# A change to a kernel

A Trainium2 kernel in Tile. Each change is traced through the code before it is run; then its result is given, and at the end why.

## The inputs

From the reference program:

~~~python
D_MODEL = 1024
BATCH = 1
SEQ = 512
DEPTH = 2
GRID_W = 64
ROPE_THETA = 10000.0
Q_BLOCK = 128
EPS = 1e-6
N_MIXERS = 2
N_MEM = 256
MEM_HEADS = 4
MEM_HEAD_DIM = 128
MEM_W = MEM_HEADS * MEM_HEAD_DIM
MLA_HEADS = 8
MLA_Q_RANK = 384
MLA_KV_RANK = 256
MLA_NOPE = 128
MLA_ROPE = 64
MLA_V = 128
MLA_IN_W = MLA_Q_RANK + MLA_KV_RANK + MLA_ROPE
GQA_HEADS = 8
GQA_KV_HEADS = 2
GQA_HEAD_DIM = 128
GQA_Q_W = GQA_HEADS * GQA_HEAD_DIM
GQA_KV_W = GQA_KV_HEADS * GQA_HEAD_DIM
GQA_IN_W = GQA_Q_W + 2 * GQA_KV_W
MIX_W = MLA_HEADS * MLA_V + MEM_W
D_FF = -(-8 * D_MODEL // (3 * 256)) * 256
kernel_name = "hybrid_mla_gqa_memory_encoder"
_drawn_inputs = setup_inputs
def setup_inputs(seed: int = 0) -> dict:
    key = jax.random.key(seed)
    ks = iter(jax.random.split(key, 32))
    n_mla = (DEPTH + 1) // 2
    n_gqa = DEPTH // 2
    def w(shape, fan_in):
        return jax.random.normal(next(ks), shape, jnp.float32) * (fan_in ** -0.5)
    def gain(shape):
        return 1.0 + 0.05 * jax.random.normal(next(ks), shape, jnp.float32)
    return {
        "x": jax.random.normal(next(ks), (BATCH, SEQ, D_MODEL), jnp.float32),
        "mem": jax.random.normal(next(ks), (BATCH, N_MEM, D_MODEL), jnp.float32),
        "mem_norm": gain((D_MODEL,)),
        "norm_mix": gain((DEPTH, D_MODEL)),
        "norm_ffn": gain((DEPTH, D_MODEL)),
        "w_out": w((DEPTH, MIX_W, D_MODEL), MIX_W),
        "w_mem_kv": w((DEPTH, D_MODEL, 2 * MEM_W), D_MODEL),
        "memq_norm": gain((DEPTH, MEM_HEAD_DIM)),
        "memk_norm": gain((DEPTH, MEM_HEAD_DIM)),
        "w_gate_up": w((DEPTH, D_MODEL, 2 * D_FF), D_MODEL),
        "w_down": w((DEPTH, D_FF, D_MODEL), D_FF),
        "mla_w_in": w((n_mla, D_MODEL, MLA_IN_W + MEM_W), D_MODEL),
        "mla_q_a_norm": gain((n_mla, MLA_Q_RANK)),
        "mla_w_q_b": w((n_mla, MLA_Q_RANK, MLA_HEADS * (MLA_NOPE + MLA_ROPE)), MLA_Q_RANK),
        "mla_kv_a_norm": gain((n_mla, MLA_KV_RANK)),
        "mla_w_kv_b": w((n_mla, MLA_KV_RANK, MLA_HEADS * (MLA_NOPE + MLA_V)), MLA_KV_RANK),
        "mla_q_norm": gain((n_mla, MLA_NOPE + MLA_ROPE)),
        "mla_k_norm": gain((n_mla, MLA_NOPE + MLA_ROPE)),
        "gqa_w_in": w((n_gqa, D_MODEL, GQA_IN_W + MEM_W), D_MODEL),
        "gqa_q_norm": gain((n_gqa, GQA_HEAD_DIM)),
        "gqa_k_norm": gain((n_gqa, GQA_HEAD_DIM)),
    }
def setup_inputs(seed=0):
    import zlib
    import numpy as np
    out = dict(_drawn_inputs(seed))
    spreads = {}
    factors = {'mem_norm': 8.0,
     'norm_mix': 5.588,
     'memq_norm': 8.0,
     'memk_norm': 8.0,
     'mla_q_a_norm': 8.0,
     'mla_kv_a_norm': 8.0,
     'mla_q_norm': 8.0,
     'mla_k_norm': 8.0,
     'gqa_q_norm': 8.0,
     'gqa_k_norm': 8.0}
    for name, (base, spread) in spreads.items():
        noise = np.random.default_rng([zlib.crc32(name.encode()), seed]).standard_normal(out[name].shape)
        drawn = base * np.exp(spread * noise) if base else spread * noise
        out[name] = __import__('jax').numpy.asarray(drawn.astype(out[name].dtype))
    for name, factor in factors.items():
        out[name] = (out[name] * factor).astype(out[name].dtype)
    return out
~~~

## The kernel

This version passes the check below. Parts that the changes do not touch are left out, as marked.

~~~python
import math
from contextlib import ExitStack
import numpy as np
import concourse.bass as bass
import concourse.tile as tile
from concourse import mybir
from concourse.masks import make_identity
from concourse._compat import with_exitstack
F32 = mybir.dt.float32
F32R = mybir.dt.float32r
I32 = mybir.dt.int32
AF = mybir.ActivationFunctionType
ALU = mybir.AluOpType
AX = mybir.AxisListType
P = 128
S = 512
D = 1024
NK = D // P
NM = 256
DFF = 2816
NF = DFF // P
EPS = 1e-6
GRID_W = 64
THETA = 10000.0
CFG = dict(last=2.5, mid=3, mgap=3, mdel=7, warm=9, npre=(3, 3), pre=(6, 5), WC=512, mm=3, sc=3, tp=2, norm='VA', G=33, T=9,
           W=7, WH=6, WF=3, RF=3, PR=4, delay=12, ssq='AV', ahead=1, gtag=('sc', 'mm', 'mm', 'mm'), LA=3, wlos='V',
           wloa='V', wlof='V', wlod='V', scl='V', rm='V', rad='V', hi='A', rawe='A', LW=2, tadd='V',
           r=(0.534, 0.925, 0.95, 5, 1.124, 0.86, 1.362))
G_MEM = 0
G_MIX = 8
G_FFN = 24
G_MEMQ = 40
G_MEMK = 42
G_QN = 44
G_KN = 45
G_QA = 46
G_KVA = 49
G_COLS = 51
@with_exitstack
def encoder_kernel(ctx: ExitStack, tc: tile.TileContext, a: dict, out: bass.AP):
    nc = tc.nc
    V, A, PE, GP = nc.vector, nc.scalar, nc.tensor, nc.gpsimd
    cp = ctx.enter_context(tc.tile_pool(name="cp", bufs=1))
    gp_ = ctx.enter_context(tc.tile_pool(name="gp", bufs=CFG["G"]))
    wpool = []
    def weight_pool(wide):
        if wpool:
            wpool[0][0].__exit__(None, None, None)
        guard = tc.tile_pool(name=nm("wp"), bufs=CFG["WF" if wide else "WH"], reuse_waits="tile")
        wpool[:] = [(guard, guard.__enter__(), 1024 if wide else CFG["WC"])]
    def wtile(dt, tag, bufs=None):
        return wpool[0][1].tile([P, wpool[0][2]], dt, tag=tag, name=nm(tag), **({"bufs": bufs} if bufs else {}))
    tp_ = ctx.enter_context(tc.tile_pool(name="tp", bufs=CFG["T"]))
    sp = ctx.enter_context(tc.tile_pool(name="sp", bufs=4))
    ps = ctx.enter_context(tc.tile_pool(name="ps", bufs=3, space=bass.MemoryType.PSUM))
    uid = [0]
    def nm(s):
        uid[0] += 1
        return f"{s}_{uid[0]}"
    def g4(shape=(P, 1024), dt=F32R, name="g"):
        return gp_.tile(list(shape), dt, tag="G", name=nm(name))
    def pair(dt=F32R, n=512, name="g"):
        t = g4((P, 2, 512), dt, name)
        return t[:, 0, :n], t[:, 1, :n]
    halves = {}
    def gt(shape=(P, 512), dt=F32R, kind=""):
        h = halves.pop((dt, kind), None)
        if h is None:
            h, halves[dt, kind] = pair(dt)
        if len(shape) == 2:
            return h[:, : shape[1]]
        if len(shape) == 3:
            return h.rearrange("p (a b) -> p a b", a=shape[1])
        return h.rearrange("p (a b c) -> p a b c", a=shape[1], b=shape[2])
    def tt(shape=(P, 512), dt=F32):
        return tp_.tile(list(shape), dt, tag="T", name=nm("t"))
    def pr():
        return tp_.tile([P, 512], F32, tag="pr", name=nm("pr"), bufs=CFG["PR"])
    def bank(tag):
        return ps.tile([P, 512], F32, tag=tag, name=nm(tag), bufs=CFG[tag])
    def small(n, tag, dt=F32, bufs=4):
        return sp.tile([P, 1 if n == 1 else 16], dt, tag=tag, name=nm(tag), bufs=bufs)[:, :n]
    def f(ap):
        return ap.bitcast(F32)
    sp.tile([P, 16], F32, tag="pad", name="pad", bufs=1)
# ... lines 86 to 89 left out
    junk = cp.tile([P, 32], F32, tag="junk", name="junk")
# ... lines 91 to 94 left out
    ident = cp.tile([P, P], F32, tag="ident", name="ident")
    make_identity(nc, ident)
    ones = cp.tile([P, 1], F32, tag="ones", name="ones")
    GP.memset(ones, 1.0)
    gains = cp.tile([P, G_COLS], F32, tag="gains", name="gains")
    nc.sync.dma_start(gains, a["gains"])
    def gcol(i):
        return gains[:, i : i + 1]
    def mm3(out, lh, rh, start, stop, skip=False):
        (lhi, llo), (rhi, rlo) = lh, rh
        PE.matmul(out, lhi, rhi, start=start, stop=False, skip_group_check=skip)
        PE.matmul(out, lhi, rlo, start=False, stop=False, skip_group_check=skip)
        PE.matmul(out, llo, rhi, start=False, stop=stop, skip_group_check=skip)
    cnt = {}
    def eng(kind):
        c = cnt.get(kind, 0)
        cnt[kind] = c + 1
        p = CFG[kind]
        return p[c % len(p)]
    phase = ["s"]
    def wsplit(raw, n, kind, neg=False):
        hi, lo = wtile(F32R, "whi"), wtile(F32R, "wlo")
        if neg:
            A.mul(hi[:, :n], raw, -1.0)
            V.scalar_tensor_tensor(lo[:, :n], raw, -1.0, f(hi[:, :n]), ALU.mult, ALU.subtract)
            return hi, lo
        A.copy(hi[:, :n], raw)
        (V if eng(kind) == "V" else GP).tensor_sub(lo[:, :n], raw, f(hi[:, :n]))
        return hi, lo
    nraw = [0]
    def load_raw(src, n):
        if wpool[0][2] == 1024:
            nraw[0] += 1
            raw = wtile(F32, "raw", CFG["RF"]) if nraw[0] % 2 and CFG["RF"] else g4(dt=F32, name="raw")
        else:
            raw = wtile(F32, "raw", CFG["W"])
        nc.sync.dma_start(raw[:, :n], src)
        return raw
    def load_w(src, n):
        return wsplit(load_raw(src, n)[:, :n], n, "wlo" + phase[0])
    def w_units(src, unit):
        n = src.shape[1] // unit
        per = max(1, wpool[0][2] // unit)
        nch = -(-n // per)
        u = 0
        for c in range(nch):
            m = (n - u + nch - c - 1) // (nch - c)
            w = load_w(src[:, u * unit : (u + m) * unit], m * unit)
            for j in range(m):
                yield wcols(w, j * unit, (j + 1) * unit)
            u += m
    def wcols(w, a0, a1):
        return w[0][:, a0:a1], w[1][:, a0:a1]
# ... lines 148 to 162 left out
    def token_rstd(ssq, n, d, tag):
        v = small(n, "rv")
        V.tensor_scalar(v, ssq, 1.0 / d, EPS, ALU.mult, ALU.add)
        y = rsqrt(v, n)
        r = small(2 * n, tag, bufs=1)
        V.tensor_copy(r[:, :n], y)
        V.tensor_mul(r[:, n:], y, y)
        return r[:, :n], r[:, n:]
    def head_scale(ssq, nt, nh, d, r, r2, tag="hs", bufs=3):
        n = nt * nh
        v = small(n, "rv")
# ... lines 174 to 181 left out
        V.tensor_mul(
            o.rearrange("p (t h) -> p t h", t=nt),
            y.rearrange("p (t h) -> p t h", t=nt),
            r.unsqueeze(2).to_broadcast([P, nt, nh]),
        )
        return o
    def head_ssq(dst, srcs, nh, d):
        q = tp_.tile([P, 512], F32, tag="sqw", name=nm("sqw"), bufs=2)
        c = 0
        for x in srcs:
            n = x.shape[-1]
            A.activation(q[:, c : c + n], x, AF.Square)
            c += n
        V.tensor_reduce(dst, q[:, :c].rearrange("p (h d) -> p h d", h=nh), AX.X, ALU.add)
    def split_gain(dst, src, g):
        if eng("hi") == "A":
            A.mul(dst[0], src, g)
        else:
            V.tensor_scalar_mul(dst[0], src, g)
        V.scalar_tensor_tensor(dst[1], src, g, f(dst[0]), ALU.mult, ALU.subtract)
    def split(dst, src):
        A.copy(dst[0], src)
        V.tensor_sub(dst[1], src, f(dst[0]))
    def acc_sq(acc, src, first):
        if first:
            A.activation(acc, src, AF.Square)
        else:
            s = tt()
            A.activation(s[:, : acc.shape[1]], src, AF.Square)
            V.tensor_add(acc, acc, s[:, : acc.shape[1]])
    def col_sums(dst, acc, nt):
        for t in range(nt):
            PE.matmul(dst[:, t : t + 1], acc[:, t * P : (t + 1) * P], ones, start=True, stop=True)
    def merge(*streams):
        live = [[off, i, g, w, False] for i, (g, w, off) in enumerate(streams)]
        now = 0.0
        while live:
            live.sort(key=lambda e: (e[0], e[1]))
            for e in list(live):
# ... lines 221 to 224 left out
                if c is not None:
                    now = max(now, e[0])
                    e[0] = (now if e[4] else e[0]) + c * e[3]
                    e[4] = False
                    break
                e[4] = True
            else:
                raise RuntimeError("streams wait for each other")
    def pipe(stages, delay=None):
        pend, mid = iter(()), []
        def small_steps(n):
            for _ in range(min(n, len(mid))):
                mid.pop(0)()
        for st in stages:
            head, tail = st[0], st[-1]
            c = 0.0
            for x in head:
                yield x
                small_steps(CFG["mid"])
                c += x or 0.0
                if c >= (delay or CFG["delay"]):
                    small_steps(len(mid))
                    y = next(pend, None)
                    if y is not None:
                        yield y
            small_steps(len(mid))
            yield from pend
            pend = tail
            mid = st[1] if len(st) == 3 else []
        if mid:
            small_steps(len(mid))
            yield CFG["last"]
        yield from pend
    def run(g):
        for _ in g:
            pass
    def tsl(x, t):
        return x[0][:, t * P : (t + 1) * P], x[1][:, t * P : (t + 1) * P]
    def w_early(src, n):
        ws = []
        for i in range(n):
            raw, hi, lo = tt(), tt(dt=F32R), tt(dt=F32R)
            nc.sync.dma_start(raw, src[:, i * 512 : (i + 1) * 512])
            split((hi, lo), raw)
            ws.append((hi, lo))
        return ws
    def k_outer(outs, acts, src, ncols, tags, pre=()):
        outs += [bank(tg)[:, :ncols] for tg in tags]
        nk = len(acts)
        rest = w_units(src[:, len(pre) * ncols :], ncols)
        for k in range(nk):
            w = pre[k] if k < len(pre) else next(rest)
            for t in range(4):
                mm3(outs[t], tsl(acts[k], t), w, k == 0, k == nk - 1)
            yield 12 * ncols / 2370
    TAGS4 = ["mm", "mm", "mm", "sc"]
    def transposes(dst, srcs):
        for i, s in enumerate(srcs):
            PE.transpose(dst[:, i * P : (i + 1) * P], s, ident)
    def rope(src, ct, st, nh, d, out):
        e = d // 4
        m1 = tt()[:, : nh * d]
        m2 = tt()[:, : nh * d]
        e1 = GP if eng("rm") == "P" else V
        e2 = GP if eng("rad") == "P" else V
        e1.tensor_mul(m1.rearrange("p (h d) -> p h d", h=nh), src.rearrange("p (h d) -> p h d", h=nh),
                     ct.unsqueeze(1).to_broadcast([P, nh, d]))
        s5 = src.rearrange("p (h a f e) -> p h a f e", h=nh, a=2, f=2)
        m5 = m2.rearrange("p (h a f e) -> p h a f e", h=nh, a=2, f=2)
        s4 = st.rearrange("p (a f e) -> p a f e", a=2, f=2)
        for i in range(2):
            V.tensor_mul(m5[:, :, :, i, :], s5[:, :, :, 1 - i, :],
                         s4[:, :, i, :].unsqueeze(1).to_broadcast([P, nh, 2, e]))
        if out is None:
            e2.tensor_add(m1, m1, m2)
            return m1
        m1, m2 = [m.rearrange("p (h d) -> p h d", h=nh).unsqueeze(2).to_broadcast([P, nh, 2, d]) for m in (m1, m2)]
        e2.tensor_add(out.rearrange("p (h c d) -> p h c d", h=nh, c=2), m1, m2)
    def rope_tables(cs, rows, row0, d, ntab):
        t_cs = gt((P, 2, 4, d), F32) if 8 * d <= 512 else None
        if t_cs is None:
            t_c, t_s = [x.rearrange("p (t d) -> p t d", t=4) for x in pair(F32)]
        else:
            t_c, t_s = t_cs[:, 0], t_cs[:, 1]
# ... lines 309 to 322 left out
        return out
    def bc_heads(ap, nh, d):
        return ap.unsqueeze(2).to_broadcast([P, nh, d])
    def scaled(src, hs, nh, d, x=None):
        x = tt()[:, : nh * d] if x is None else x
        e = GP if eng("scl") == "P" and src is x else V
        e.tensor_mul(x.rearrange("p (h d) -> p h d", h=nh), src.rearrange("p (h d) -> p h d", h=nh),
                     bc_heads(hs, nh, d))
        return x
    def raw_copy(src, n):
        x = tt()[:, :n]
        (A.copy if eng("rawe") == "A" else V.tensor_copy)(x, src)
        return x
    def heads_T(res, xs, cols, g, ntok=4):
        for c in cols:
            tb = bank("tp")
            transposes(tb, [x[:, c : c + P] for x in xs])
            q = pair()
            if g is None:
                split(q, tb)
            else:
                split_gain(q, tb, g)
            res.append(q)
            yield 0.5
    def proj2(outs, ws, acts, t, n, tag):
        b = bank(tag)[:, :n]
        for k, w in enumerate(ws):
            mm3(b, tsl(acts[k], t), w, k == 0, k == len(ws) - 1)
        outs.append(b)
    def flat_scale(x, hs, d):
        n = hs.shape[1]
        x3 = x.rearrange("p (h d) -> p h d", h=n)
        (GP if eng("scl") == "P" else V).tensor_mul(x3, x3, bc_heads(hs, n, d))
    ncnt = [0]
    def norm(p, rs):
        e = CFG["norm"][ncnt[0] % len(CFG["norm"])]
        ncnt[0] += 1
        if e == "V":
            V.tensor_scalar_mul(p, p, rs)
        elif e == "A":
            A.mul(p, p, rs)
        else:
            GP.tensor_mul(p, p, rs.to_broadcast(list(p.shape)))
    def softmax_p(sc, n, scale_ap):
        negm = small(1, "negm", bufs=6)
        V.tensor_reduce(negm, sc, AX.X, ALU.max, negate=True)
# ... lines 369 to 403 left out
        def __init__(self, key, q, ready, get, otag):
            self.key, self.q, self.ready, self.get, self.otag = key, q, ready, get, otag
        def front(self):
            passes, vt, scales, out = self.get()
            q = self.q
            sc = bank("sc")
            for i, (lq, rk) in enumerate(passes):
                PE.matmul(sc, lq[:, q * P : (q + 1) * P], rk, start=i == 0, stop=i == len(passes) - 1)
            self.p = softmax_p(sc, S, None if scales is None else scales[q])
            return 0.22 * len(passes)
        def turn(self):
            half, j = divmod(self.q, 2)
            if j == 0:
                self.pt[self.key, half] = [g4((P, 4, 256), name="pt") for _ in range(2)]
            pt = self.pt[self.key, half]
            tb = bank("tp")
            transposes(tb, [self.p[:, k * P : (k + 1) * P] for k in range(4)])
            split((pt[0][:, :, j * P : (j + 1) * P], pt[1][:, :, j * P : (j + 1) * P]),
                  tb.rearrange("p (k q) -> p k q", k=4))
            return 0.5
# ... lines 424 to 440 left out
        def __init__(self, key, half, ready, get, otag):
            self.key, self.half, self.ready, self.get, self.otag = key, half, ready, get, otag
# ... lines 443 to 463 left out
        def turn(self):
            tb = bank("tp")
            tb4 = tb.rearrange("p (k j q) -> p k j q", k=2, j=2)
            for j in range(2):
                for k in range(2):
                    PE.transpose(tb4[:, k, j, :], self.p[j][:, k * P : (k + 1) * P], ident)
            pt = [x.rearrange("p (k q) -> p k q", k=2) for x in pair()]
            split(pt, tb.rearrange("p (k q) -> p k q", k=2))
            self.pt = pt
            return 0.5
        def back(self):
            q, kt, vt, scales, out = self.get()
            half, pt = self.half, self.pt
            if half == 0:
                self.o[self.key] = bank(self.otag)
            o = self.o[self.key]
            for k in range(2):
                mm3(o[:, half * 256 : (half + 1) * 256], vt[k], (pt[0][:, k, :], pt[1][:, k, :]), k == 0, k == 1)
            if half == 1:
                split(out, o)
            return 0.7
    def hd(v, h):
        return v[0][:, h * P : (h + 1) * P], v[1][:, h * P : (h + 1) * P]
# ... lines 487 to 510 left out
        def k_head():
            outs = []
            yield from mem_part(l, 0, outs, hm)
            xs.extend(raw_copy(o, 512) for o in outs)
            ssq = small(8, "ssqm")
            for t in range(2):
                head_ssq(ssq[:, 4 * t : 4 * t + 4], [xs[t]], 4, P)
            ssqs.append(ssq)
# ... lines 519 to 537 left out
        def v_head():
            outs = []
            yield from mem_part(l, 1, outs, hm)
            for t in range(2):
                v = pair()
                split_gain(v, outs[t], r_mem[0][:, t : t + 1])
                vts.append(v)
        return [(k_head(), k_tail()), (v_head(), iter(()))]
    OTAG = ("mm", "mm", "mm", "sc")
    def out_block(bs, ts, acts, kp, w, first, last):
        for t in ts:
            for j in range(2):
                mm3(bs[t], tsl(acts[2 * kp + j], t), w[j], first and j == 0, last and j == 1)
            yield 1.36
    def out_prefix(l, acts, banks, pre, n, tag, ready):
        while not ready():
            yield None
        banks += [bank(tag) for _ in range(n)]
        for kp in range(3):
            yield from out_block(banks, range(n), acts, kp, list(w_units(a["w_out"][l, 0, kp], 512)), kp == 0, False)
        pre.append(w_early(a["w_out"][l, 0, 3], 2))
        while (l, 7) not in fin:
            yield None
        weight_pool(True)
        pre.append(list(w_units(a["w_out"][l, 0, 4], 512)))
    def x_T(X, k):
        tb = bank("tp")
        transposes(tb, [X[t][:, k * P : (k + 1) * P] for t in range(4)])
        return tb
    def add_x(X, c, bs, sq, ts=range(4), neg=False):
        for t in ts:
            xc = X[t][:, c * 512 : (c + 1) * 512]
            if neg:
                V.tensor_sub(xc, xc, bs[t])
            else:
                V.tensor_add(xc, bs[t], xc)
            A.activation(tt(), xc, AF.Square, accum_out=sq[:, 4 * c + t : 4 * c + t + 1])
    def w_out(l, acts, banks, pre, X, g0, first, early):
        sq = small(8, f"sq{l}", bufs=1)
        R = [[g4((P, 2, 512), F32, "hr") for _ in range(2)] for _ in range(2)]
        rows = [[[r[:, :, h * 256 : (h + 1) * 256] for r in R[c]] for h in range(2)] for c in range(2)]
        tmp = {}
        def scale_rows(c):
            for k in range(4):
                A.mul(R[c][k // 2][:, k % 2], x_T(X, 4 * c + k), gcol(g0 + 4 * c + k))
        def operand(src):
            res = []
            for i in range(2):
                o = g4((P, 2, 2, 256), name="op")
                split((o[:, 0], o[:, 1]), src[i])
                res.append(o)
            return res
        def sums(x, y, op):
            o = g4((P, 2, 2, 256), F32, "hs")
            o = [o[:, i] for i in range(2)]
            for i in range(2):
                op(o[i], x[i], y[i])
            return o
        def neg_sum(o, x, y):
            V.scalar_tensor_tensor(o, x, -1.0, y, ALU.mult, ALU.subtract)
        def get(name):
# ... lines 599 to 614 left out
            return operand(sums(tmp["S2"], a12, neg_sum))
        n = len(banks)
        steps = [(0, kp, range(4)) for kp in range(3, 6)]
        for kp in range(6):
            steps.append((1, kp, range(4)))
            if kp < 3:
                steps.append((0, kp, range(n, 4)))
        ws = list(pre)
        bs = [banks + [bank(OTAG[t]) for t in range(n, 4)], None]
        for i, (c, kp, ts) in enumerate(steps):
            for c2, kp2, _ in steps[len(ws) : i + 1 + CFG["LW"]]:
                ws.append(list(w_units(a["w_out"][l, c2, kp2], 512)))
            if i == 0 and l == 0:
                for t in range(4):
                    X[t] = g4(dt=F32, name="x")
                    nc.sync.dma_start(X[t], a["x"][t])
            if c == 1 and kp == 0:
                bs[1] = [bank(x) for x in ("sc", "sc", "mm", "mm")]
            if i + CFG["LW"] >= len(steps):
                early(get)
            for t in ts:
                late = c == 0 and t >= n
                run(out_block(bs[c], [t], acts, kp, ws[i], kp == (3 if late else 0), kp == (2 if late else 5)))
            if (c, kp) == (0, 5):
                add_x(X, 0, bs[0], sq, range(n))
            elif (c, kp) == (0, 2):
                add_x(X, 0, bs[0], sq, range(n, 4))
            elif (c, kp) == (1, 3):
                scale_rows(0)
                first()
        add_x(X, 1, bs[1], sq, range(4))
        def stats():
            tot = small(4, "sqt")
            V.tensor_add(tot, sq[:, :4], sq[:, 4:])
            r, nr = token_rstd(tot, 4, D, f"rf{l}")
            V.tensor_scalar_mul(nr, r, -1.0)
            return r, nr
        return stats
    PROD = ["P1", "P7", "P2", "P5", "P6", "P4", "P3"]
    AOP = dict(P1="A11", P7="S3", P2="A12", P5="S1", P6="S2", P4="A22", P3="S4")
    def ffn(l, X, acts, banks, pre, g0, emit):
        phase[0] = "f"
        NG, KS = 6, 4
        raws = {}
        ops = {}
        AT = {}
        def width(g):
            return 512 if g < 5 else 256
        def ntile(g):
            return 2 if g < 5 else 1
        def w_src(g, q):
            return [a["w_gu"][l, g, q, i] for i in range(2)] if g < 5 else [a["w_gl"][l, q]]
        def load_q(g, q):
            if g < NG and (g, q) not in raws:
                raws[g, q] = [load_raw(x, 1024) for x in w_src(g, q)]
        def dma_add(g, q, by, i):
            GP.dma_start(raws[g, q][i], w_src(g, by)[i], accum_op=ALU.add)
        def prep(g, p, i):
            b11, b12, b21, b22 = [raws[g, q][i] if (g, q) in raws else None for q in range(4)]
            if p == "P7":
                if g > 0:
                    V.tensor_add(b12, b12, b22)
                src = b12
            elif p in ("P1", "P5"):
                src = b11
            elif p == "P2":
                src = b21
            elif p == "P6":
                V.tensor_add(b11, b11, b22)
                src = b11
            elif p == "P4":
                V.tensor_add(b11, b11, b21)
                src = b11
            else:
                src = b22
            w = wsplit(src, 1024, "wlof")
            if p == "P1":
                dma_add(g, 0, 1, i)
            return w
        steps = [(g, p, i) for g in range(NG) for p in PROD for i in range(ntile(g))]
        steps += [("d", p, i) for p in PROD for i in range(4)] + [("d", c, k) for c in (1, 0) for k in range(2 * KS, NF // 2)]
        ready = {}
        nprep = [0]
        def ahead(n):
            while nprep[0] < min(n, len(steps)):
                g, p, i = steps[nprep[0]]
                if g == NG - 1 and p in ("P6", "P4"):
                    down_loads(p)
                if g == "d":
                    ready[g, p, i] = prep_down(p, i)
                    nprep[0] += 1
                    continue
                if g == i == 0:
                    ops[p] = getop[0](AOP[p])
                if i == 0:
                    for q in {"P1": [1, 3], "P7": [2]}.get(p, []):
                        load_q(g, q)
                    if p == "P6":
                        load_q(g + 1, 0)
                    if p == "P3":
                        load_q(g + 1, 1)
                ready[g, p, i] = prep(g, p, i)
                nprep[0] += 1
        getop = [None]
        def early(get):
            if getop[0] is None:
                getop[0] = get
                ahead(1)
            else:
                ahead(2)
        def first():
            load_q(0, 0)
            load_q(0, 1)
            for i in range(2):
                dma_add(0, 1, 3, i)
        stats = w_out(l, acts, banks, pre, X, g0, first, early)
        st = {}
        def two():
            return [tt() for _ in range(2)]
        def act_T(g, act):
            n = width(g)
            for j in range(n // P):
                fb = 4 * g + j
                if fb % 2 == 0:
                    AT[fb // 2] = g4((P, 2, 512), F32, "at")
                tb = bank("tp")
                transposes(tb, [act[t][:, j * P : (j + 1) * P] for t in range(4)])
                A.copy(AT[fb // 2][:, fb % 2], tb)
        def post(g, p):
            n = width(g)
            if p == "P1":
                st["p1"] = two()
                for t in range(2):
                    A.copy(st["p1"][t][:, :n], st["A"][t])
            elif p == "P7":
                st["p7"] = two()
                for t in range(2):
                    A.copy(st["p7"][t][:, :n], st["B"][t])
            elif p == "P2":
                st["gs"] = [pr(), pr()]
                for t in range(2):
                    A.activation(st["gs"][t][:, :n], st["A"][t], AF.Silu, scale=r[0][:, t : t + 1])
            elif p == "P5":
                st["p5"] = two()
                for t in range(2):
                    V.tensor_add(st["p5"][t][:, :n], st["C"][t], st["p7"][t][:, :n])
            elif p == "P6":
                for t in range(2):
                    w, z = st["p1"][t][:, :n], st["p5"][t][:, :n]
                    V.tensor_add(w, st["D"][t], w)
                    V.tensor_add(z, z, w)
            elif p == "P4":
                for t in range(2):
                    w, z, q = [st[x][t][:, :n] for x in ("p1", "p5", "p7")]
                    V.tensor_add(q, st["B"][t], w)
                    A.activation(q, q, AF.Silu, scale=r[0][:, 2 + t : 3 + t])
                    V.scalar_tensor_tensor(z, z, r[1][:, 2 + t : 3 + t], q, ALU.mult, ALU.mult)
            else:
                for t in range(2):
                    w, q = st["p1"][t][:, :n], st["gs"][t][:, :n]
                    V.tensor_add(w, st["C"][t], w)
                    V.scalar_tensor_tensor(w, w, r[1][:, t : t + 1], q, ALU.mult, ALU.mult)
                return [st["p1"][0], st["p1"][1], st["p5"][0], st["p5"][1]]
        BANK = dict(P1="A", P7="B", P2="A", P5="C", P6="D", P4="B", P3="C")
        dn = {}
        asp = {}
        def w_dn(c, kp, dst):
            nc.sync.dma_start(dst, a["w_dn"][l, c, kp])
            return dst
        def down_loads(p):
            for i in range(KS):
                k = ("t0" if p == "P6" else "t3", i)
                if k not in dn:
                    dn[k] = w_dn(0 if p == "P6" else 1, i, g4(dt=F32, name="raw"))
                    if p == "P4":
                        GP.dma_start(dn[k], a["w_dn"][l, 1, KS + i], accum_op=ALU.add)
        def prep_down(p, i):
            if p in (0, 1):
# ... lines 793 to 796 left out
                return w, asp[i]
            (a11, a21), (a12, a22) = [[AT[k][:, :, h * 256 : (h + 1) * 256] for h in range(2)] for k in (i, KS + i)]
            def new():
                return tt().rearrange("p (a b) -> p a b", a=2)
            if p in ("P2", "P3"):
                raw = load_raw(a["w_dn"][l, int(p == "P3"), KS + i], 1024)
            else:
                raw = dn["t3" if p == "P7" else "t0", i]
# ... lines 805 to 822 left out
        def post_down(p):
            if p in ("P1", "P7"):
                st[p] = two()
                for t in range(2):
                    A.copy(st[p][t], st[BANK[p]][t])
            for t in range(2):
                w, z = st["P1"][t], (st["P7"][t] if p != "P1" else None)
                if p == "P5":
                    V.tensor_add(z, st["C"][t], z)
                    V.tensor_add(z, z, w)
                elif p == "P6":
                    V.tensor_add(w, st["D"][t], w)
        pend = None
        s = 0
        for g in range(NG):
            n = width(g)
            for p in PROD:
                bk = BANK[p]
                first = p in ("P1", "P7", "P5", "P6")
                if first:
                    st[bk] = [bank(x)[:, :n] for x in ("mm", "sc")]
                for i in range(ntile(g)):
# ... lines 845 to 847 left out
                    for j in range(per):
                        k = i * per + j
                        o = ops[p][k // 2]
                        for t in range(2):
                            lh = o[:, 0, k % 2, t * P : (t + 1) * P], o[:, 1, k % 2, t * P : (t + 1) * P]
                            mm3(st[bk][t], lh, (hi[:, j * n : (j + 1) * n], lo[:, j * n : (j + 1) * n]),
                                first and k == 0, k == 3, skip=p in ("P2", "P4", "P3"))
                    s += 1
                act = post(g, p)
                if g == 0 and p == "P7":
                    r = stats()
                if p == "P1" and pend is not None:
                    act_T(g - 1, pend)
                    pend = None
            pend = act
        for p in PROD:
            bk = BANK[p]
            first = p in ("P1", "P7", "P5", "P6")
            if first:
                st[bk] = [bank(x) for x in (("tp", "tp") if bk == "D" else ("mm", "sc"))]
            for i in range(KS):
                ahead(s + 1 + CFG["LW"])
                (hi, lo), o = ready.pop(("d", p, i))
                for j in range(2):
                    for t in range(2):
                        lh = o[:, 0, j, t * P : (t + 1) * P], o[:, 1, j, t * P : (t + 1) * P]
                        mm3(st[bk][t], lh, (hi[:, j * 512 : (j + 1) * 512], lo[:, j * 512 : (j + 1) * 512]),
                            first and i == j == 0, i == KS - 1 and j == 1, skip=p in ("P2", "P4", "P3"))
                s += 1
            post_down(p)
            if p == "P1":
                act_T(NG - 1, pend)
        sq = small(8, f"sd{l}", bufs=1)
        for c in (1, 0):
            bs = st["C"] + st["D"] if c else st["A"] + st["B"]
            for kp in range(2 * KS, NF // 2):
                ahead(s + 1 + CFG["LW"])
                (hi, lo), (ah, al) = ready.pop(("d", c, kp))
                for t in range(4):
                    for j in range(2):
                        cs_ = slice(j * 512 + t * P, j * 512 + (t + 1) * P)
                        mm3(bs[t], (ah[:, cs_], al[:, cs_]), (hi[:, j * 512 : (j + 1) * 512], lo[:, j * 512 : (j + 1) * 512]),
                            False, kp == NF // 2 - 1 and j == 1, skip=True)
                s += 1
                if c and kp == 2 * KS:
                    for t in range(2):
                        w, z = st["P1"][t], st["P7"][t]
                        V.tensor_sub(X[t][:, 512:], X[t][:, 512:], w)
                        V.tensor_sub(X[2 + t][:, 512:], X[2 + t][:, 512:], z)
                        V.tensor_add(X[2 + t][:, :512], X[2 + t][:, :512], w)
                    emit("weights")
                if c == 0 and kp == NF // 2 - 2:
                    emit(1)
            if l == 0:
                add_x(X, c, bs, sq, neg=c == 1)
            else:
                for t in range(4):
                    xc = X[t][:, c * 512 : (c + 1) * 512]
                    if c:
                        V.tensor_sub(xc, xc, bs[t])
                    else:
                        V.tensor_add(xc, bs[t], xc)
                    nc.sync.dma_start(out[t * P : (t + 1) * P, c * 512 : (c + 1) * 512], xc)
        emit(0)
        phase[0] = "a"
        if l == 0:
            tot = small(4, "sqt")
            V.tensor_add(tot, sq[:, :4], sq[:, 4:])
            return tot
    MSC = P ** -0.5
    QSC = 192 ** -0.5
    R = CFG["r"]
    h0 = []
    cb = [bank(t) for t in ("mm", "mm", "mm", "sc", "sc")]
    xts = []
    def load_x(k):
        if k < NK:
            xt = gt(dt=F32, kind="x")
            nc.sync.dma_start(xt, a["xT"][k])
            xts.append(xt)
    acc_x = gt(dt=F32)
    load_x(0)
    for k in range(NK):
# ... lines 931 to 935 left out
        acc_sq(acc_x, xt, k == 0)
        h0.append(h)
        for o in range(5):
            mm3(cb[o], ws[o], h0[k], k == 0, k == NK - 1)
# ... lines 940 to 946 left out
    for o in range(5):
        c = pair()
        split_gain(c, cb[o], gcol(G_QA + o))
        acc_sq(acc_c[0 if o < 3 else 1], cb[o], o in (0, 3))
        cs.append(c)
    rc = small(16, "rc", bufs=1)
    rq, rkv, rq2, rkv2 = rc[:, 0:4], rc[:, 4:8], rc[:, 8:12], rc[:, 12:16]
    rqs = small(12, "rqs", bufs=1)
    rqb = rqs[:, 0:4].unsqueeze(1).unsqueeze(3).to_broadcast([P, 2, 4, 2])
    rq2b = rqs[:, 4:12].rearrange("p (c t) -> p c t", c=2).unsqueeze(3).to_broadcast([P, 2, 4, 2])
    def c_stats():
        cst = bank("tp")
# ... lines 959 to 991 left out
        m1, m2 = tt()[:, :256], tt()[:, :256]
# ... lines 993 to 997 left out
        m1, m2 = [m.rearrange("p (t d) -> p t d", t=4).unsqueeze(2).to_broadcast([P, 4, 2, 64]) for m in (m1, m2)]
# ... lines 999 to 1001 left out
    def kma_tail():
        yield from heads_T(mq, xa, [0, P], gcol(G_MEMQ))
        tb = bank("tp")
        transposes(tb, [kr_[0][:, t * P : (t + 1) * P] for t in range(4)])
        kpe.extend(pair())
        split(kpe, tb)
        yield 0.5
    def kmb_head():
        ob = []
        yield from k_outer(ob, h0, a["w_kmb"], 256, TAGS4)
        xw = [tt() for _ in range(2)]
        for t in range(4):
            A.copy(xw[t // 2][:, t % 2 * 256 : (t % 2 + 1) * 256], ob[t])
        for i in range(2):
            head_ssq(smq[:, 8 + 4 * i : 12 + 4 * i], [xw[i]], 4, P)
        xb.extend(xw[t // 2][:, t % 2 * 256 : (t % 2 + 1) * 256] for t in range(4))
        phase[0] = "a"
    kh, qh, qp, vt = [], [], [], []
    COLS = [h * P for h in range(4)]
    def q_group(g, tag, qxs, pxs, mid):
        ws = list(w_units(a["w_qb"][g], 384))
        ssn = small(16, "ssq")
# ... lines 1024 to 1034 left out
        m1, m2 = tt(), tt()
# ... lines 1036 to 1039 left out
        def scale():
            v = small(16, "rv")
            V.tensor_mul(v.rearrange("p (c t h) -> p c t h", c=2, t=4),
                         ssn.rearrange("p (c t h) -> p c t h", c=2, t=4), rq2b)
            V.tensor_scalar_add(v, v, EPS)
            y = rsqrt(v, 16)
            V.tensor_mul(hs.rearrange("p (c t h) -> p c t h", c=2, t=4), y.rearrange("p (c t h) -> p c t h", c=2, t=4),
                         rqb)
        def swap(i):
            V.tensor_mul(m4[:, :, i, :], p4[:, :, 1 - i, :], s4[:, :, i, :])
        def twice(i):
            x1, x2 = [m[:, 256 * i : 256 * (i + 1)].rearrange("p (h d) -> p h d", h=4).unsqueeze(2)
                      .to_broadcast([P, 4, 2, 64]) for m in (m1, m2)]
            (GP if eng("rad") == "P" else V).tensor_add(x[i].rearrange("p (h c d) -> p h c d", h=4, c=2), x1, x2)
# ... lines 1054 to 1056 left out
                lambda: (GP if eng("rm") == "P" else V).tensor_mul(m1, px, tab_q[0]), lambda: swap(0), lambda: swap(1),
                lambda: twice(0), lambda: twice(1)]
        qxs += [qx[t // 2][:, t % 2 * 256 : (t % 2 + 1) * 256] for t in range(4)]
        pxs += [x[i][:, j : j + 256] for i in range(2) for j in (0, 256)]
    def kv_group(g, tag, kxs, mid):
        ws = list(w_units(a["w_kvb"][g], 512))
        ssq = small(8, "ssq")
# ... lines 1064 to 1078 left out
    def pe_T(prs):
        for h in range(2):
            tb = bank("tp")
            transposes(tb, [prs[t][:, h * P : (h + 1) * P] for t in range(4)])
            q = gt(kind="qp")
            A.copy(q, tb)
            V.tensor_sub(q[64:], tb[64:], f(q[64:]))
            qp.append(q)
            yield 0.5
    def group_stages(g, tag):
        xq, xk, xp, mq_, mk_ = [], [], [], [], []
        def kv_head():
            while g > CFG["ahead"] and outs[2 * (g - CFG["ahead"]) - 1] is None:
                yield None
            yield from kv_group(g, tag, xk, mk_)
        return [(q_group(g, tag, xq, xp, mq_), mq_, chain(heads_T(qh, xq, [0, P], gcol(G_QN)), pe_T(xp))),
                (kv_head(), mk_, heads_T(kh, xk, [0, P], gcol(G_KN)))]
    def chain(*gs):
        for g in gs:
            yield from g
    outs = [None] * 12
    done = [0]
    def head0(h):
        def get():
            if outs[h] is None:
                outs[h] = pair()
            passes = [(qh[h][0], kh[h][0]), (qh[h][1], kh[h][0]), (qh[h][0], kh[h][1]),
                      (qp[h], kpe[0]), (qp[h], kpe[1])]
            g = h // 2
            return passes, [hd(v, h % 2) for v in vt[4 * g : 4 * g + 4]], None, outs[h]
        def ready():
            return min(len(qh), len(kh), len(qp)) > h and len(vt) >= 4 * (h // 2) + 4 and len(kpe) == 2
        return [SelfUnit((0, h), q, ready, get, "sc") for q in range(4)]
    mkt, mvt, sq0 = [], [], []
    def memhead(l, h, mq_, mkt_, mvt_, scales, outs_):
        def get():
            if outs_[8 + h] is None:
                outs_[8 + h] = pair()
            return mq_[h], mkt_[h], [hd(v, h) for v in mvt_], scales(h), outs_[8 + h]
        def ready():
            return len(mq_) > h and len(mkt_) > h and len(mvt_) == 2
        return [MemUnit((l, h), half, ready, get, "sc") for half in range(2)]
    def scales0(h):
        if not sq0:
            v = small(16, "rv")
            o = small(16, "sq0", bufs=1)
            r4, r24 = [x.unsqueeze(1).unsqueeze(3).to_broadcast([P, 2, 4, 2]) for x in (r0, r02)]
            s4, v4, o4 = [x.rearrange("p (c t h) -> p c t h", c=2, t=4) for x in (smq, v, o)]
            V.tensor_mul(v4, s4, r24)
# ... lines 1128 to 1130 left out
            V.tensor_mul(o4, y.rearrange("p (c t h) -> p c t h", c=2, t=4), r4)
            sq0.append(o4)
        return sq0[0][:, h // 2, :, h % 2]
    banks, out_pre = [], []
    def mem_first():
        while len(xb) < 4:
            yield None
        yield 0.0
# ... lines 1139 to 1143 left out
    merge((units_stream(units), R[0], 0),
          (pipe([(kma_head(), kma_tail()), (kmb_head(), heads_T(mq, xb, [0, P], gcol(G_MEMQ)))]
                + [st for g in range(4) for st in group_stages(g, CFG["gtag"][g])]), R[1], 0),
          (chain(mem_first(), pipe(mem_stages(0, mkt, mvt), CFG["mdel"])), R[2], R[3]),
          (out_prefix(0, outs, banks, out_pre, CFG["npre"][0], "mm", lambda: (0, CFG["pre"][0]) in fin and len(mvt) == 2), 1, 0))
    X = [None] * 4
    h1 = []
    gin_pre = []
    def emit0(c):
        if c == "weights":
            gin_pre.extend(w_early(a["w_gin"][0], 2))
            return
        for k in range(4):
            h = pair()
            split_gain(h, x_T(X, 4 * c + k), gcol(G_MIX + 8 + 4 * c + k))
            h1.append(h)
    sq1 = ffn(0, X, outs, banks, out_pre, G_FFN, emit0)
    weight_pool(False)
    tab_q1, tab_k1 = rope_tables(a["rope_gqa"], a["rows"], 384, 128, 2)
    rr = []
    kh1, vt1, qh1, mq1, qsc = [], [], [], [], []
    def gin(outs_, i):
        return k_outer(outs_, h1, a["w_gin"][i], 512, TAGS4, gin_pre if i == 0 else ())
    kvo, krs = [], []
    def rope_steps(x, t_c, t_s, nh, d):
        m = []
        def cosine():
            m1, m2 = tt()[:, : nh * d], tt()[:, : nh * d]
            m.extend((m1, m2))
            (GP if eng("rm") == "P" else V).tensor_mul(m1.rearrange("p (h d) -> p h d", h=nh),
                                                       x.rearrange("p (h d) -> p h d", h=nh),
                                                       t_c.unsqueeze(1).to_broadcast([P, nh, d]))
        def sine():
            x5 = x.rearrange("p (h a f e) -> p h a f e", h=nh, a=2, f=2)
            m5 = m[1].rearrange("p (h a f e) -> p h a f e", h=nh, a=2, f=2)
            s4 = t_s.rearrange("p (a f e) -> p a f e", a=2, f=2)
            for i in range(2):
                V.tensor_mul(m5[:, :, :, i, :], x5[:, :, :, 1 - i, :],
                             s4[:, :, i, :].unsqueeze(1).to_broadcast([P, nh, 2, e4(d)]))
        def both():
            (GP if eng("rad") == "P" else V).tensor_add(x, m[0], m[1])
        return [cosine, sine, both]
    def e4(d):
        return d // 4
    kv_mid, q_mid, qm_mid = [], [[], []], []
    def kv1_head():
        o = []
        yield from gin(o, 0)
        kvo.extend(raw_copy(x, 512) for x in o)
        krs.extend(x[:, :256] for x in kvo)
        ssq = small(8, "ssq")
        hs = []
        def stats():
            r1, r12 = token_rstd(sq1, 4, D, "r1")
            r1s = small(4, "r1s", bufs=1)
            V.tensor_scalar_mul(r1s, r1, MSC)
            rr.extend((r1, r12, r1s))
        def value(t):
            v = gt((P, 2, 256))
            split_gain((v[:, 0], v[:, 1]), kvo[t][:, 256:], rr[0][:, t : t + 1])
            vt1.append((v[:, 0], v[:, 1]))
        def ssqs(i):
            head_ssq(ssq[:, 4 * i : 4 * i + 4], [kvo[2 * i + j][:, :256] for j in range(2)], 4, P)
        m = [stats, lambda: ssqs(0), lambda: ssqs(1), lambda: hs.append(head_scale(ssq, 4, 2, P, rr[0], rr[1]))]
        for t in range(4):
            m.append(lambda t=t: flat_scale(kvo[t][:, :256], hs[0][:, 2 * t : 2 * t + 2], P))
            m += rope_steps(kvo[t][:, :256], tab_k1[0][:, t], tab_k1[1][:, t], 2, P)
        m += [lambda t=t: value(t) for t in range(4)]
        kv_mid.extend(m)
    def q1_head(c, xs):
        qo = []
        yield from gin(qo, 2 + c)
        ssq = small(16, "ssq")
        qo = [raw_copy(x, 512) for x in qo]
        xs.extend(qo)
        m = [lambda t=t: head_ssq(ssq[:, 4 * t : 4 * t + 4], [qo[t]], 4, P) for t in range(4)]
        for t in range(4):
            m += rope_steps(qo[t], tab_q1[0][:, t], tab_q1[1][:, t], 4, P)
        m.append(lambda: qsc.append(head_scale(ssq, 4, 4, P, rr[2], rr[1], f"qs{c}", 1)))
        q_mid[c].extend(m)
    smem = []
    qmo = []
    def qm1_head():
        o = []
        yield from gin(o, 1)
        qmo.extend(raw_copy(x, 512) for x in o)
        sq = small(16, "ssq")
        qm_mid.extend([lambda t=t: head_ssq(sq[:, 4 * t : 4 * t + 4], [qmo[t]], 4, P) for t in range(4)])
        qm_mid.append(lambda: smem.append(head_scale(sq, 4, 4, P, rr[2], rr[1], "smem", 1)))
    COLS = [h * P for h in range(4)]
    outs1 = [None] * 12
    def head1(h):
        kv = h // 4
        def get():
            if outs1[h] is None:
                outs1[h] = pair()
            k, q, sc = kh1[kv], qh1[h], qsc[kv]
            passes = [(q[0], k[0]), (q[1], k[0]), (q[0], k[1])]
            return (passes, [hd(v, kv) for v in vt1],
                    [sc[:, 4 * t + h % 4 : 4 * t + h % 4 + 1] for t in range(4)], outs1[h])
        return [SelfUnit((1, h), q, lambda: len(qh1) > h, get, "sc") for q in range(4)]
    xq0, xq1 = [], []
    mkt1, mvt1 = [], []
# ... lines 1247 to 1259 left out
    def emit1(c):
        pass
    ffn(1, X, outs1, banks, out_pre, G_FFN + 8, emit1)
    wpool[0][0].__exit__(None, None, None)
def _rope_const(seq, dim):
    rows = seq // GRID_W
    row = np.repeat(np.arange(rows, dtype=np.float32), GRID_W)
    col = np.tile(np.arange(GRID_W, dtype=np.float32), rows)
# ... lines 1268 to 1276 left out
def _swap(g):
    e = g.shape[0] // 4
    return g.reshape(2, 2, e)[:, ::-1].reshape(-1)
def _pk(w, n):
    k, c = w.shape
    return w.reshape(k // (P * n), n, P, c).transpose(0, 2, 1, 3).reshape(k // (P * n), P, n * c)
def _cols(v):
    return v.reshape(-1, P).T
def _layout(i):
# ... lines 1286 to 1296 left out
    q2, q2s = np.tile(qn[P:], 2), np.tile(_swap(qn[P:]), 2)
# ... lines 1298 to 1300 left out
    arr["rope_mla2"] = np.tile(arr["rope_mla"].reshape(2, P, 4, 1, 64), (1, 1, 1, 2, 1)).reshape(2, P, 512)
# ... lines 1302 to 1326 left out
def kernel(**inputs):
# ... lines 1328 to 1334 left out
    for name, v in lay.items():
        arrays[f"in_{name}"] = v
        aps[name] = nc.dram_tensor(f"in_{name}", v.shape, _mybir.dt.from_np(v.dtype), kind="ExternalInput").ap()
    out = nc.dram_tensor("out", (S, D), F32, kind="ExternalOutput").ap()
# ... lines 1339 to 1343 left out
~~~

## The check

Each version is built for the chip and then run in the instruction-level simulator with its race detector on. The run must end, and the outputs must be finite and agree with the reference within bounds. A version can fail by a data race, a semaphore race, a deadlock, NaN or inf, wrong values, a read of memory that it has not written, or a refusal by the build. The simulator fills memory that was never written with NaN and refuses most reads of bytes that still belong to an earlier tile. Tile gives a tile its slot at its first write; tiles of one tag take their slots in the order in which the code first writes them, while other ready work may be reordered; a deadlock over slots is found when the kernel is built.

## Change 1, to the kernel above

~~~diff
--- before.py
+++ after.py
@@ -243,7 +243,6 @@
                 small_steps(CFG["mid"])
                 c += x or 0.0
                 if c >= (delay or CFG["delay"]):
-                    small_steps(len(mid))
                     y = next(pend, None)
                     if y is not None:
                         yield y
@@ -654,7 +653,7 @@
     AOP = dict(P1="A11", P7="S3", P2="A12", P5="S1", P6="S2", P4="A22", P3="S4")
     def ffn(l, X, acts, banks, pre, g0, emit):
         phase[0] = "f"
-        NG, KS = 6, 4
+        NG, KS = 6, 5
         raws = {}
         ops = {}
         AT = {}
@@ -692,7 +691,7 @@
                 dma_add(g, 0, 1, i)
             return w
         steps = [(g, p, i) for g in range(NG) for p in PROD for i in range(ntile(g))]
-        steps += [("d", p, i) for p in PROD for i in range(4)] + [("d", c, k) for c in (1, 0) for k in range(2 * KS, NF // 2)]
+        steps += [("d", p, i) for p in PROD for i in range(KS)] + [("d", c, k) for c in (1, 0) for k in range(2 * KS, NF // 2)]
         ready = {}
         nprep = [0]
         def ahead(n):
@@ -751,7 +750,7 @@
                 for t in range(2):
                     A.copy(st["p7"][t][:, :n], st["B"][t])
             elif p == "P2":
-                st["gs"] = [pr(), pr()]
+                st["gs"] = two()
                 for t in range(2):
                     A.activation(st["gs"][t][:, :n], st["A"][t], AF.Silu, scale=r[0][:, t : t + 1])
             elif p == "P5":
~~~

### Trace

1. The diff, hunk by hunk.
 - `pipe`: the flush `small_steps(len(mid))` before a pending tail step goes.
 - `ffn`: `KS` goes from 4 to 5; it indexes `AT`, `dn`, `w_dn`, and bounds the loops over residue pairs.
 - `steps`: the down entries go from `range(4)` to `range(KS)`, 7·5 entries.
 - `post`: `st["gs"]` moves from tag "pr" to tag "T", two [P, 512] F32 tiles.

2. Tag "T" first: do 9 slots suffice? In a group, `p1` (2), `p7` (2), `gs` (2) and `p5` (2) make 8. At the next P1, the old `act` (4 tiles) plus the new `p1` (2) make 6, and `act_T` then reads the four old ones. P7 brings 4, P2 6, P5 8. Consumers precede each ninth tile in program order, so this closes. `gs` is written by `A.activation` over `[:, :n]` and read over the same `[:, :n]` at P3.

3. Index ranges with `KS` = 5. `prep_down` reads `AT[i]` and `AT[KS + i]`, i = 0..4, so `AT[9]` at most. `act_T(4)` writes fb 16..19, hence `AT[8]` and `AT[9]`, and it runs after (5, P1). The first down prep comes later, near (5, P4) with `LW` = 2. `AT[10]` comes from `act_T(NG - 1)` after down P1 and only the residue pair needs it. `w_dn[l, c, kp]` is used to kp = 10, inside `NF // 2` = 11 pairs. Steps and consumer agree: 35 down entries, then (1, 10) and (0, 10).

4. Tag "G" (33 slots): do ten `dn` tiles, formerly eight, lock it? About the prep of (5, P4): X 4, AT 10, dn 10, operands P5, P6, P4, P3 8, and perhaps two raw tiles, some 34. The late DMA waits for the P5 matmuls to free two operands. Their weights are split already and they do not need that DMA, so no cycle shows. In the down phase X 4, AT 11, dn 10 leave 8 slots. Most of `prep_down` is left out, so its own tiles cannot be counted.

5. Accumulation groups in the down part. `first and i == j == 0` still opens each bank, and `i == KS - 1` closes it. The residue loop runs `range(10, 11)`, so kp = 10 only, with `start` False and `stop` at j == 1. The banks keep their bits, so it accumulates. Five Strassen pairs per half (kp 0..4, 5..9) plus pair 10 cover all 11. Whether `_layout` fixes signs by pair is not printed.

6. The emits inside that loop. `if c and kp == 2 * KS` meets kp = 10 with c = 1: the corrections to X and `emit("weights")` run. Next, `if c == 0 and kp == NF // 2 - 2` asks for kp = 9. Formerly `range(8, 11)` held 9; now `range(10, 11)` does not. Is `emit(1)` called elsewhere? The only other calls are `emit("weights")` and `emit(0)`. So `emit(1)` is never called.

7. What depends on it: `emit0(1)` appends four `h1` entries, from columns 512..1023 of X; `emit0(0)` appends the other four. `h1` now holds 4 pairs, all from columns 0..511. In `gin`, `k_outer` sets `nk = len(acts)` = 4 and closes at k == 3. No index fails: `pre` gives two weights and `rest` two more. The contraction covers 512 of 1024 features. Moreover the weights taken first are those formerly met by the `emit(1)` entries, so activations and weights do not correspond. The results are finite, and layer 1's Q, K, V and memory queries are wrong.

8. The removed flush. A tail may now start with mid steps left. For layer 1, `kv_mid` has 4 + 16 + 4 = 24 steps, three per trip. With eight k trips of 12·512/2370 = 2.59, the threshold 12 would be met at trip 5 with 15 done, before token tile 3 is scaled. With `nk` = 4 the sum is 10.4, below 12, so under the default delay the flush after the head finishes them. The layer 1 `pipe` call is left out. In layer 0, the kv and q heads' yields are left out, so whether a `twice` step could follow its transpose is not decidable.

9. Weighing. The loss of `emit(1)` holds on every schedule, builds, and leaves finite numbers from written memory. The G pressure and the flush are only possible faults. The forecast is wrong values from layer 1's half contraction.

Verdict before the run: it gives wrong values (chance of passing: 2 in 100).

### Result

The version deadlocked.

~~~text
DeadlockException: Deadlock detected!
Tile tp_1595_7156 (needed by I-7157, InstMatmult from kernel.py::282) is waiting for a slot of tag 'tp' of pool 'ps' (bufs=2); all of that tag's slots are held by tp_1578_7111, tp_1587_7134.
Tile t_1571_7086 (needed by I-7088, InstTensorTensor from kernel.py::1180) is waiting for a slot of tag 'T' of pool 'tp' (bufs=9); all of that tag's slots are held by t_1525_6922, t_1526_6924, t_1527_6926, t_1528_6928, t_1566_7076, t_1567_7078, t_1568_7080, t_1569_7082, t_1570_7085.
Tile whi_1728_7609 (needed by I-7611, InstTensorCopy from kernel.py::121) is waiting for a slot of tag 'whi' of pool 'wp_1468' (bufs=6); all of that tag's slots are held by whi_1610_7192, whi_1626_7249, whi_1643_7312, whi_1661_7371, whi_1706_7524, whi_1717_7559.
Tile raw_1765_7741 (needed by I-7742, InstDMACopy from kernel.py::131) is waiting for a slot of tag 'raw' of pool 'wp_1468' (bufs=7); all of that tag's slots are held by raw_1708_7528, raw_1727_7607, raw_1730_7613, raw_1738_7638, raw_1748_7673, raw_1751_7679, raw_1756_7713.
If the tiles on a line above must be live at the same time, raise bufs= for their tag or give some of them another tag.
  line 1338, in kernel: with _tile.TileContext(nc) as tc:
~~~

## Trying a fix

Tag T is full: t_1525 to t_1528 fit the four `qo` copies of layer 1's `q1_head(0)`, t_1566 to t_1569 the next head's four, t_1570 a rope's `m1`; t_1571, written in `sine`, is `m2`, the tenth of 9. Steps 6 and 7 found why: with `KS` = 5 the c = 0 loop holds only kp = 10, `NF // 2 - 2` is 9, `emit(1)` never runs, and `k_outer` has 4 trips. They do 12 of the 17 steps of `q_mid[0]`, so token 3 ropes after the copies. The call must return on kp = 10; a larger `T` would leave half the contraction. With eight trips the removed flush bites: threshold 12 falls at trip 5, after 15 steps, and the key tail would likely transpose tokens 2 and 3 unfinished. That line is a fault too and returns.

~~~diff
--- before.py
+++ after.py
@@ -244,4 +244,5 @@
                 c += x or 0.0
                 if c >= (delay or CFG["delay"]):
+                    small_steps(len(mid))
                     y = next(pend, None)
                     if y is not None:
@@ -896,5 +897,5 @@
                         V.tensor_add(X[2 + t][:, :512], X[2 + t][:, :512], w)
                     emit("weights")
-                if c == 0 and kp == NF // 2 - 2:
+                if c == 0 and kp == NF // 2 - 1:
                     emit(1)
             if l == 0:
~~~

`emit(1)` now runs once, after `add_x` has finished columns 512..1023 and released the D banks, so `h1` regains eight pairs in weight order. The flush completes the mid steps before a tail and before the next copies, so ropes need at most 4 + 2 tiles of T. `KS` = 5 and `gs` in T stay. Left-out `prep_down` or `_layout` lines might assume four pairs, and layer 1's `ffn` is untested; both weigh little, since the printed sums need no sign by pair. Chance of passing: 85 in 100.

The patched version passed the check.

The run confirms that the two lines together clear the deadlock and give right values; the patched version was not run on a chip. The patch cures the fault but gives up the flush removal, which no run tested alone. The try's "threshold 12" assumes the default delay, since layer 1's `pipe` call is left out. Its "at most 4 + 2" omits the memory head's two `raw_copy` tiles, which make 8 if live together.

## Why change 1 failed

A tile's slot is freed only after its last reader, and readers held in a `mid` list come after whatever the next head allocates before they run. In `pipe`, `for x in head:` exhausts the generator, the code after its last yield included, before the closing `small_steps(len(mid))`. Eight trips of three steps are enough to end `kv_mid`'s 24 steps before the next head's copies; in the kernel above, under the default delay, the flush already ended them at the fifth trip. With four trips, `both`, which would free `m1`, needs `m2`, and the `qo` tiles of `q1_head(0)` stay held, it seems, for a `heads_T` in the lines left out.

The flush has a rule of its own: a tail may read a tile only after the mid steps that rewrite that tile in place. Its removal did not cause this deadlock: the yields total 10.4, so under the default delay of 12 it would not have run.

On a chip. The build stops while the instructions are being ordered, so no program exists and nothing reaches a chip.

The trace in hindsight. Step 8 fell short. It wrote "the flush after the head finishes them", which is so, but did not count the tiles that the head's own tail code takes before this flush. The generator must be exhausted first, so the copies that the head makes after its last yield, such as those of `qo = [raw_copy(x, 512) for x in qo]` in `q1_head`, precede it. Step 2 counted tag "T" only inside `ffn`, and no step recounted it in layer 1 after step 7 had changed the trip count.

Steps 6 and 7 were right that `emit(1)` is lost and that layer 1 would contract 4 entries. The wrong values forecast from it were not run, since the build stopped first. In the patched version the condition fires at kp = 10. Step 9 ranked a later consequence above a slot shortage that the build meets first. Its word "builds" was false: the loss of `emit(1)` is what stops the build.

To carry over. When a changed loop bound shortens a list that paces interleaved work, recount which deferred steps remain when the generator's code after its last yield runs, and add up the live tiles of each tag at that point against `bufs`.
